# A change to a kernel

A Trainium2 kernel in raw Bass. Each change is traced through the code before it is run; then its result is given, and at the end why.

## The inputs

From the reference program:

~~~python
D_MODEL = 1024
BATCH = 1
SEQ = 256
DEPTH = 1
D_MIX = D_MODEL
ATTN_HEAD_DIM = 64
ATTN_HEADS = (D_MIX // 2) // ATTN_HEAD_DIM
ATTN_WIDTH = ATTN_HEADS * ATTN_HEAD_DIM
DILATED_PATTERNS = ((128, 1), (512, 4), (2048, 16))
ALIBI_MAX_BIAS = 8.0
HGRN_KEY_DIM = 128
HGRN_VAL_DIM = 128
HGRN_HEADS = (D_MIX - ATTN_WIDTH) // HGRN_VAL_DIM
HGRN_WIDTH = HGRN_HEADS * HGRN_VAL_DIM
HGRN_FDIM = HGRN_HEADS * HGRN_KEY_DIM
HGRN_CHUNK = 64
IN_SPLITS = (ATTN_WIDTH, ATTN_WIDTH, ATTN_WIDTH, HGRN_FDIM, HGRN_FDIM, HGRN_FDIM, HGRN_WIDTH, HGRN_WIDTH)
D_IN = 3 * ATTN_WIDTH + 3 * HGRN_FDIM + 2 * HGRN_WIDTH
N_EXPERTS = 16
CAPACITY_FACTOR = 2
D_FF_EXPERT = D_MODEL
NORM_EPS = 1e-6
NEG_INF = -1e30
HEAD_DIM = 64
D_RWKV = D_MODEL // 2
RWKV_HEADS = D_RWKV // HEAD_DIM
DECAY_LORA = 64
ICL_LORA = 64
GATE_LORA = 128
RWKV_GN_EPS = 64e-5
D_MOBA = D_MODEL // 2
MOBA_HEADS = D_MOBA // HEAD_DIM
MOBA_BLOCK = 256
MOBA_TOPK = 3
MOBA_Q_CHUNK = 32
D_SSM = D_MODEL // 2
def setup_inputs(seed=0):
    out = dict(first_inputs(seed))
    for name, value in second_inputs(seed + 1).items():
        if name != "x":
            out[name + "_2"] = value
    return out
def setup_inputs(seed=0):
    import zlib
    import numpy as np
    out = dict(_drawn_inputs(seed))
    spreads = {}
    factors = {'attn_q_norm_w': 5.498,
     'attn_k_norm_w': 5.786,
     'hgrn_lb_fwd': 4.572,
     'hgrn_lb_bwd': 6.532,
     'hgrn_out_norm_w': 3.288,
     'norm2_w': 2.838,
     'rwkv_w2_2': 5.016,
     'rwkv_a0_2': 8.0,
     'rwkv_k_k_2': 37.032,
     'rwkv_k_a_2': 5.346,
     'rwkv_ln_w_2': 34.56,
     'rwkv_ln_b_2': 64.0,
     'ssm_a_re_2': 200.0,
     'ssm_glu_b_2': 58.331,
     'gate_b_2': 4.498,
     'router_group_b_2': 19.154,
     'router_expert_b_2': 17.732,
     'ln2_b_2': 2.735,
     'ssm_a_im_2': 53.736,
     'ssm_b_re_2': 57.872,
     'ssm_b_im_2': 64.0,
     'ssm_c_re_2': 64.0,
     'ssm_c_im_2': 64.0,
     'ssm_log_dt_2': 46.176}
    for name, (base, spread) in spreads.items():
        noise = np.random.default_rng([zlib.crc32(name.encode()), seed]).standard_normal(out[name].shape)
        drawn = base * np.exp(spread * noise) if base else spread * noise
        out[name] = jnp.asarray(drawn.astype(out[name].dtype))
    for name, factor in factors.items():
        out[name] = (out[name] * factor).astype(out[name].dtype)
    return out
~~~

## The kernel

This version passes the check below. Parts that the changes do not touch are left out, as marked.

~~~python
from contextlib import ExitStack
import numpy as np
import concourse.bass as bass
from concourse import mybir
F32 = mybir.dt.float32
ALU = mybir.AluOpType
ACT = mybir.ActivationFunctionType
AXX = mybir.AxisListType.X
P = 128
SEQ = 256
NT = SEQ // P
DM = 1024
KD = DM // P
# ... lines 14 to 16 left out
E1, CAP, FF1 = 16, 32, 1024
# ... lines 18 to 69 left out
SHARED = {
# ... lines 71 to 76 left out
    "pu_out0": ("n1_rows", 2), "ssm_bT": ("n1_T", 4), "ssm_rotated": ("p1_out0", 6),
# ... lines 78 to 89 left out
    "rw_y2_out": ("hg_sd", 1), "rw_gn_sd": ("n2_squares", 4), "pn_out0": ("n2_sd", 1),
    "pt_out1": ("r_exp", 1), "mb_exp": ("r_gated_T", 4), "x2_turned": ("b2_turned", 4),
# ... lines 92 to 98 stand in the diff
    "m2_silu": ("rw_ms", 1), "m2_hid": ("rw_bonus", 1), "m2_y0": ("rw_cum_before", 1),
    "m2_added": ("rw_scaled", 1), "l2_mean": ("rw_T", 8), "l2_var": ("rw_products_out", 10),
# ... lines 101 to 105 left out
class Stage:
    def __init__(self, tensor=None, vector=None, scalar=None, gpsimd=None, sync=None, done=None, held=(),
                 mag=None, v=None, y=None, parts=None):
        self.parts = parts
        self.tensor, self.vector, self.scalar, self.gpsimd, self.sync = tensor, vector, scalar, gpsimd, sync
        self.done, self.held, self.mag, self.v, self.y = done, held, mag, v, y
# ... lines 112 to 117 left out
    return Stage(tensor=whole(tensor), vector=whole(vector), scalar=whole(scalar),
                 parts=(tensor, vector, scalar), **other)
def take_turns(eng, order, **named):
    programs = {letter: program(eng) for letter, program in named.items()}
    for which in order + "".join(letter * 99 for letter in named):
# ... lines 123 to 136 left out
    def take(self, name, n, top=False):
        order = list(enumerate(self.free_list))
        for j, (a, b) in reversed(order) if top else order:
            if b - a >= n:
                a = b - n if top else a
                self.free_list[j] = (self.free_list[j][0], a) if top else (a + n, b)
                self.held[name] = self.log[name] = (a, a + n)
                return self.tensor[:, a:a + n]
        raise MemoryError(f"{name} {n} {self.free_list} {self.held}")
# ... lines 146 to 159 left out
def two_blocks(nc, D, const_at, stop=99):
    ctx = ExitStack()
    sems = {}
    def inc(name):
        while name in SHARED:
            name = SHARED[name][0]
        if name not in sems:
            sems[name] = ctx.enter_context(nc.semaphore(name))
        return sems[name]
    def count(name, n):
        base, first = 0, name
        while name in SHARED:
            base += SHARED[name][1]
            name = SHARED[name][0]
        return inc(first), n + base
    with ctx:
# ... lines 176 to 179 left out
        cols = Columns(arena, SLOTS * UNIT, TOTAL)
# ... lines 181 to 216 left out
        ident = const("ident")
        begin = ctx.enter_context(nc.sbuf_tensor("begin", [1, E2 + 8], mybir.dt.int32))
        x_sb = cols.take("x", NT * DM).rearrange("p (t d) -> p t d", t=NT)
        def bank(b, n=512):
            return psum[:, b, 0:n]
        def banks(b, n):
            return psum[:, b:b + n, :].rearrange("p b n -> p (b n)")
# ... lines 224 to 241 left out
        U_B2 = U_E1 + UNITS_E1
        B2_SLOTS = 3
        b2_order = [n for n in e1_order[-6:] if n >= SLOTS - B2_SLOTS]
        OFF_SSM, OFF_MOBA, OFF_GATE = 3328, 1792, 3840
        b2 = [column_unit(D["w_in_2"], OFF_SSM, 512)]
# ... lines 247 to 252 left out
        U_SSM, U_RWKV, U_LORA, U_GLU, U_GATE, U_UP, U_OUT2 = (U_B2 + x for x in (0, 1, 4, 6, 9, 15, 18))
        U_MOBA = [U_B2 + x for x in (5, 7, 8)]
        U_END = U_B2 + len(b2)
        def slot_number(u):
            if u < U_E1:
                return u % A_SLOTS
            if u < U_B2:
                return e1_order[u - U_E1]
            return b2_order[(u - U_B2) % B2_SLOTS]
        def slot(u, k, n):
            return ring[slot_number(u)][:, 0:k * n].rearrange("p (k n) -> p k n", k=k)
# ... lines 264 to 266 left out
        def load_unit(sp, u, unit):
            src, k, n = unit
            before = [v for v in range(u) if slot_number(v) == slot_number(u)]
            if before:
                sp.wait_ge(*count("units_used", before[-1] + 1))
            sp.dma_start(slot(u, k, n), src).then_inc(inc(f"slot_loaded{slot_number(u)}"), 16)
        def load_inputs(sp):
            sp.dma_start(x_sb, D["x"].rearrange("(t p) d -> p t d", p=P)).then_inc(inc("x_loaded"), 16)
            sp.dma_start(const_sb[:, 0:STAYS], D["consts"][:, 0:STAYS]).then_inc(inc("first_loaded"), 16)
            sp.dma_start(vec_sb, D["vectors"][:, 0:n_vec]).then_inc(inc("first_loaded"), 16)
            load_unit(sp, 0, first_units[0])
            sp.dma_start(const_sb[:, STAYS:], D["consts"][:, STAYS:n_const]).then_inc(inc("const_loaded"), 16)
# ... lines 279 to 283 left out
        def rms_rows(tag, src, ready, out, scratch):
            ss, sd, rs = tiny(2), tiny(2), tiny(2)
            def scalar(act):
                act.wait_ge(*count(*ready))
                for t in range(NT):
                    act.activation(scratch, src[:, t], ACT.Square, accum_out=ss[:, t:t + 1])\
                       .then_inc(inc(tag + "_squares"), 1)
                    act.wait_ge(*count(tag + "_squares", t + 1))
                act.wait_ge(*count(tag + "_ms", 1))
                act.activation(sd, rs, ACT.Sqrt).then_inc(inc(tag + "_sd"), 1)
            def vector(dve):
                dve.wait_ge(*count(tag + "_squares", NT))
                dve.tensor_scalar(rs, ss, 1.0 / DM, RMS_EPS, ALU.mult, ALU.add).then_inc(inc(tag + "_ms"), 1)
                dve.wait_ge(*count(tag + "_sd", 1))
                dve.wait_ge(*count(*ready))
                vchain(dve)(dve.reciprocal(rs, sd))
                for t in range(NT):
                    dve.tensor_scalar(out[:, t], src[:, t], rs[:, t:t + 1], None, ALU.mult)\
                       .then_inc(inc(tag + "_rows"), 1)
            return Stage(scalar=scalar, vector=vector)
        def transpose_rows(tag, src, out, ready, weight=None):
            def tensor(pe):
                pe.wait_ge(*count("first_loaded", 32))
                pe.wait_ge(*count(*ready))
                for j in range(KD // 2):
                    for k in (2 * j, 2 * j + 1):
                        for t in range(NT):
                            mm = pe.transpose(bank(j)[:, (k % 2) * SEQ + t * P:(k % 2) * SEQ + (t + 1) * P],
                                              src[:, t, k * P:(k + 1) * P], ident)
                    mm.then_inc(inc(tag + "_turned"), 1)
            def vector(dve):
                dve.wait_ge(*count("first_loaded", 32))
                for j in range(KD // 2):
                    dve.wait_ge(*count(tag + "_turned", j + 1))
                    for k in (2 * j, 2 * j + 1):
                        src_ps = bank(j)[:, (k % 2) * SEQ:(k % 2 + 1) * SEQ]
                        if weight is None:
                            ins = dve.tensor_copy(out[:, k], src_ps)
                        else:
                            ins = dve.tensor_scalar(out[:, k], src_ps, weight[:, k:k + 1], None, ALU.mult)
                    ins.then_inc(inc(tag + "_T"), 1)
            return Stage(tensor=tensor, vector=vector)
# ... lines 326 to 333 left out
            return the_chain["a"]
        def gchain(pool):
# ... lines 336 to 342 stand in the diff
            def tensor(pe):
                pe.wait_ge(*count(*ready))
                for sem, n in after:
                    pe.wait_ge(*count(sem, n))
                finished = 0
                for j, (u, kind, sub, n, kt, out) in enumerate(jobs):
                    w = slot(u, kt, n)
                    unit_ready(pe, u)
                    if j >= n_places:
                        pe.wait_ge(*count(f"{tag}_out{(j - n_places) % lanes}", (j - n_places) // lanes + 1))
                    b = bank(places[j % n_places])
                    blocks = [(b[:, 0:n], None)] if kind == "tok" else \
# ... lines 355 to 360 stand in the diff
                            else:
                                mm = pe.matmul(o, w[:, k, c:c + P], lhs[:, k, :],
                                               start=(k == 0), stop=(k == kt - 1))
                            if finished:
                                mm.then_inc(inc("units_used"), 1)
                                finished = 0
                            if kind == "tok" and k == kt // 2 - 1 or kind == "T" and k == kt - 1 and c // P % 2 == 0:
                                yield
                    mm.then_inc(inc(tag + "_product"), 1)
                    finished = j + 1 == len(jobs) or jobs[j + 1][0] != u
                    if j + 1 < len(jobs):
                        yield
                pe.wait_ge(*count(tag + "_product", len(jobs)))
                pe.sem_inc(inc("units_used"), 1)
            def copies(eng, lane, copy):
                for j, (u, kind, sub, n, kt, out) in enumerate(jobs):
                    if j % lanes == lane:
                        eng.wait_ge(*count(tag + "_product", j + 1))
                        b = bank(places[j % n_places])
                        src = b[:, 0:n] if kind == "tok" else b.rearrange("p (e s) -> p e s", e=2)
                        copy(eng, out, src).then_inc(inc(f"{tag}_out{lane}"), 1)
                        yield
            return in_parts(tensor, lambda dve: copies(dve, 0, v_copy), lambda act: copies(act, 1, a_copy),
                         done=[(f"{tag}_out{n}", (len(jobs) + lanes - 1 - n) // lanes) for n in range(lanes)])
# ... lines 385 to 393 left out
        by_scalar = dict(lanes=1, v_copy=lambda act, out, src: act.activation(out, src, ACT.Copy))
        jobs = [(3 + u, "tok", t, 512, KD, qkv[:, t, 512 * u:512 * u + 512]) for u in range(3) for t in range(NT)]
        proj1 = project("p1", hT, ("n1_T", KD // 2), jobs, after=[("hg_sigmoids", 6)], places=(3,), **by_scalar)
        jobs = [(6 + u, "tok", t, 512, KD, ig[:, t, 512 * u:512 * u + 512]) for u in range(2) for t in range(NT)]
        proj2 = project("p2", hT, ("n1_T", KD // 2), jobs, after=[*proj1.done, ("hg_low", 1)], places=(3, 2), **by_scalar)
        def attention(tag, src, inputs_done, out, mask, norm, banks_free=(), qkT=None, out_banks=(7, 7), second_free=()):
# ... lines 400 to 554 left out
            def vector(dve):
                if norm:
                    yield from prepare(dve)
                yield from softmax(dve)
# ... lines 559 to 562 left out
        def hgrn():
# ... lines 564 to 612 left out
                pe.sem_inc(inc("units_used"), 1)
# ... lines 614 to 685 left out
            def levels(dve):
                step = vchain(dve)
                dve.wait_ge(*count("const_loaded", 32))
                for l in range(7):
                    n = 1 << l
                    for half, number in halves(l):
                        dve.wait_ge(*count("hg_level", number))
                        part = slice(half * (512 >> l), (half + 1) * (512 >> l))
# ... lines 694 to 724 left out
            def rows(dve):
# ... lines 726 to 740 left out
                for sem, n in proj2.done:
# ... lines 742 to 780 left out
            def products(pe):
# ... lines 782 to 791 left out
                for sem, n in proj2.done:
                    pe.wait_ge(*count(sem, n))
                for j in range(2):
                    for c in (2 * j, 2 * j + 1):
                        for t in range(NT):
                            mm = pe.transpose(bank(2 + j)[:, (c % 2) * SEQ + t * P:(c % 2) * SEQ + (t + 1) * P],
                                              o_sb[:, t, c * P:(c + 1) * P], ident)
                    mm.then_inc(inc("hg_turned"), 1)
                    yield
            return Stage(tensor=project_gates, parts=((level_products, products), (bounds, gates, levels, spots, rows),
# ... lines 802 to 804 left out
                     "hg_low", "hg_near", "hg_o", "hg_score")
        cols.release("mixT")
# ... lines 807 to 813 stand in the diff
        ones_row = hid_T = before_router2
        gated, crossed = h2[:, 0], h2[:, 1]
        gated_T = ring[6][:, 0:1024].rearrange("p (g s) -> p g s", g=4)
        gated_T2 = ring[6][:, 1024:2048].rearrange("p (g s) -> p g s", g=4)
        y_of_four = ring[6][:, 2048:3072]
        xin = xin.rearrange("p (e k c) -> p e k c", e=E1, k=KD)
        FIRST = 4
        def out_and_route():
            aff = tiny(NT * E1).rearrange("p (t e) -> p t e", t=NT)
            squares, ms, sd, rs = tiny(4), tiny(NT), tiny(NT), tiny(NT)
            nmax, total, best, slot_of = tiny(NT), tiny(NT), tiny(8), tiny(NT * E1)
            wr = w_router.rearrange("p (k e) -> p k e", k=KD)
            logits = [bank(4, E1), bank(0, E1)]
# ... lines 827 to 858 left out
            def tensor(pe):
# ... lines 860 to 867 left out
                def route(t, ks):
                    pe.wait_ge(*count("n2_T", 2 * t + ks[-1] // 4 + 1))
# ... lines 870 to 881 left out
                pe.sem_inc(inc("units_used"), 2)
# ... lines 883 to 902 left out
            def gather(pe, k, o, slots):
                for t in range(NT):
                    by_four = h2[:, t].rearrange("p (h q j) -> p h j q", h=2, j=4)
# ... lines 906 to 918 left out
            def turn_gated(pe, n):
                src = (gated, crossed)[n // 2].rearrange("p (t c) -> p t c", t=NT)
# ... lines 921 to 955 left out
            def vector(dve):
                step = vchain(dve)
                def add_out(t, c):
                    dve.wait_ge(*count("o1_product", 2 * t + c + 1))
                    part = x_sb[:, t, 512 * c:512 * (c + 1)]
                    dve.tensor_tensor(part, part, bank(2 * t + c), ALU.add).then_inc(inc("o1_out0"), 1)
# ... lines 962 to 988 left out
                dve.tensor_tensor(aff, aff, along(total, E1, 2), ALU.mult).then_inc(inc("r_aff"), 1)
# ... lines 990 to 997 left out
                dve.tensor_tensor(place[0:E1], place[0:E1], picked[0:E1], ALU.mult).then_inc(inc("r_slots"), 1)
# ... lines 999 to 1016 left out
            def gpsimd(pool):
# ... lines 1018 to 1021 left out
                for h in range(2):
                    for e in range(2):
                        c = slice(CAP * e, CAP * e + CAP)
                        last = pool.tensor_tensor(o[:, :, 1 - h, c], i[:, :, h, c], along(w[:, :, h, e], CAP, 2), ALU.mult)
                last.then_inc(inc("r_gated_crossed"), 1)
            return Stage(tensor=tensor, vector=vector, scalar=scalar, gpsimd=gpsimd,
                         parts=(gather_other, take_other, turn_gated, copy_gated, gate, project_first, weights_first))
        routing = out_and_route()
# ... lines 1030 to 1036 stand in the diff
            beside = {0: range(0, 3), 1: range(3, 6), 2: range(6, KD)}
            def sync(sp):
                for e in range(E1):
                    for j, (name, half) in enumerate(weights):
# ... lines 1041 to 1043 left out
                        if U_E1 + 4 <= u < U_E1 + 8:
                            sp.wait_ge(*count("hg_out", 2))
                            sp.wait_ge(*count("da_out", HEADS // 2))
# ... lines 1047 to 1064 stand in the diff
                    for which, (ps, sem) in enumerate(((gate_ps, "e1_gate"), (up_ps, "e1_up"))):
                        for half in range(2):
                            if e == 0 and which == 0:
                                pe.wait_ge(*count("r_xin", half + 1))
                            unit_ready(pe, u + 2 * which + half)
# ... lines 1070 to 1081 stand in the diff
                        gather_other(pe, k)
                    if e == 3:
                        pe.wait_ge(*count("r_xin", 2 + KD))
# ... lines 1085 to 1102 stand in the diff
                                               w[:, j, 512 * n:512 * n + 512],
                                               start=(half == 0 and j == 0), stop=(half == 1 and j == 3))
                        mm.then_inc(inc("units_used" if half == 0 else "e1_down"), 1)
                    if e == 3:
                        turn_gated(pe, 3)
                    if e % 4 == 3:
                        pe.wait_ge(*count("e1_down", e + 1))
                        pe.sem_inc(inc("units_used"), 1)
                        combine(e // 4)
# ... lines 1112 to 1118 stand in the diff
                    act.wait_ge(*count("e1_turned", e + 1))
                    act.activation(hid_T, turned_ps[:, 0:256], ACT.Copy).then_inc(inc("e1_hid_T"), 1)
                    if e == 3:
                        copy_gated(act, 3)
                    if e == GIVEN_UP // 6:
# ... lines 1124 to 1145 stand in the diff
        moe1 = experts1()
        cols.release("slot7", "slot8", "slot9")
# ... lines 1148 to 1156 left out
            def scalar(act):
                act.wait_ge(*count("first_loaded", 32))
                act.activation(v["dt"], vec["log_dt"], ACT.Exp).then_inc(inc("ssm_dt"), 1)
                act.wait_ge(*count("ssm_half", 1))
                act.activation(v["s"], v["half"], ACT.Sin)
                act.activation(v["c"], v["t0"], ACT.Sin).then_inc(inc("ssm_sines"), 1)
# ... lines 1163 to 1182 left out
                step(dve.tensor_scalar(v["half"], v["y"], 0.5, 1.5707963, ALU.mult, ALU.min))
                step(dve.tensor_scalar(v["half"], v["half"], -1.5707963, None, ALU.max))
# ... lines 1185 to 1208 left out
        def ssm_tables():
            v = ssm_par.v
            cos3, sin3 = ssm_cos, ssm_sin
            def scalar(act):
                act.wait_ge(*count("units_used", U_E1 + GIVEN_UP))
                act.wait_ge(*count("r_gated_turned", 4))
                act.dma_start(bc_sb, D["ssm_bc"]).then_inc(inc("ssm_bc_loaded"), 16)
            def gpsimd(pool):
                step = gchain(pool)
                pool.wait_ge(*count("ssm_params", 1))
                pool.wait_ge(*count("units_used", U_E1 + GIVEN_UP))
# ... lines 1220 to 1267 left out
        def load_block2(sp):
            for n, unit in enumerate(b2):
                if n == B2_SLOTS:
                    sp.wait_ge(*count("r_gated_T", 4))
                    sp.dma_start(const_sb[:, STAYS:], D["consts"][:, STAYS:n_const]).then_inc(inc("const_again"), 16)
                    sp.wait_ge(*count("e1_down", E1))
                    sp.dma_start(w_router2, D["w_router_2"].rearrange("(k p) e -> p k e", p=P)).then_inc(inc("late_loaded"), 16)
# ... lines 1275 to 1290 stand in the diff
            ts = cols.take("ssm_t", 1024, top=True).rearrange("p (r s) -> p r s", r=2)
            pr = cols.take("ssm_p", 2048, top=True).rearrange("p (r s) -> p r s", r=4)
# ... lines 1293 to 1297 left out
            def tensor(pe):
                pe.wait_ge(*count("ssm_tables", 1))
                pe.wait_ge(*count("pu_out0", 1))
                pe.wait_ge(*count("pu_out1", 1))
                for r, src in enumerate((bb_re, bb_im)):
                    for q in range(4):
                        mm = pe.transpose(bank(r)[:, q * P:(q + 1) * P], src[:, q * P:(q + 1) * P], ident)
                    mm.then_inc(inc("ssm_b_turned"), 1)
                pe.wait_ge(*count("ssm_bT", 1))
                def drive(s):
                    if s >= 2:
                        pe.wait_ge(*count("ssm_rotated", s - 1))
# ... lines 1310 to 1336 left out
            def vector(dve):
# ... lines 1338 to 1341 left out
                dve.tensor_copy(bT.rearrange("p r q s -> p (r q s)"), banks(0, 2)).then_inc(inc("ssm_bT"), 1)
# ... lines 1343 to 1346 left out
                for s in range(HB):
# ... lines 1348 to 1358 left out
                    dve.tensor_tensor(ts_[:, 1], re, sn, ALU.mult).then_inc(inc("ssm_rotated"), 1)
# ... lines 1360 to 1362 left out
                    for r in range(2):
                        for i in range(2):
                            tile = 2 * s + i
                            part = x[:, r, i]
# ... lines 1367 to 1380 left out
            def scalar(act):
                inner = ts.rearrange("p r s -> p (r s)")
                act.wait_ge(*count("ssm_gelu_inner", 1))
                act.activation(inner, inner, ACT.Sigmoid, scale=float(2 * np.sqrt(2 / np.pi))).then_inc(inc("ssm_gelu_sigmoid"), 1)
            def gpsimd(pool):
                for s in range(HB):
# ... lines 1387 to 1394 left out
                    pool.tensor_tensor(pr[:, 3], x[:, 1], c, ALU.mult).then_inc(inc("ssm_products"), 1)
# ... lines 1396 to 1402 left out
        def glu_gate():
            def scalar(act):
                for sem, n in glu_proj.done:
                    act.wait_ge(*count(sem, n))
                for c in range(4):
                    ins = act.activation(zg[:, 4 + c], zg[:, 4 + c], ACT.Sigmoid, bias=vec["glu_b"][:, 4 + c:5 + c])
                ins.then_inc(inc("glu_sigmoid"), 1)
            def vector(dve):
                for sem, n in glu_proj.done:
                    dve.wait_ge(*count(sem, n))
                dve.wait_ge(*count("glu_sigmoid", 1))
                for c in range(4):
                    ins = dve.scalar_tensor_tensor(ycT[:, c], zg[:, c], vec["glu_b"][:, c:c + 1], zg[:, 4 + c],
                                                   ALU.add, ALU.mult)
                ins.then_inc(inc("glu_out"), 1)
            return Stage(vector=vector, scalar=scalar)
# ... lines 1419 to 1421 left out
        jobs = [(U_MOBA[c], "tok", t, 512, KD, qkv2[:, t, 512 * c:512 * (c + 1)]) for c in range(3) for t in range(NT)]
        gates = half_ring[:, 6144:12288].rearrange("p (c s) -> p c s", c=3 * KD)
        gate_jobs = [(U_GATE + c, "T", s, 512, KD, 4 * c + 2 * s) for c in range(6) for s in range(2)]
        jobs += gate_jobs[0:4]
        def copy_or_gate(act, out, src):
            if not isinstance(out, int):
                return act.activation(out, src, ACT.Copy)
            for e in range(2):
# ... lines 1430 to 1437 stand in the diff
            gn = take("gn", 2 * HW)
            rv = {n: gn[:, HW * j:HW * j + HW] for j, n in enumerate(("gn_w", "gn_b"))}
# ... lines 1440 to 1444 left out
            rv |= {n: more_rows[:, HW * j:HW * j + HW] for j, n in enumerate(("k_k", "k_a", "r_k"))}
# ... lines 1446 to 1467 left out
            y_sb = tok("y")
            ysq = xv
            flat4 = lambda a: a.rearrange("p t g s -> p (t g) s")
            both, after, eye = const("before_upto"), const("after"), const("eye64")
# ... lines 1472 to 1476 left out
            def scalar(act):
                act.wait_ge(*count("ssm_gelu_inner", 1))
                act.dma_start(first_rows, row_source("mu", "a0")).then_inc(inc("rw_rows_loaded"), 16)
                act.dma_start(wa, D["lora_wa"]).then_inc(inc("rw_lora_loaded"), 16)
                act.dma_start(wg, D["lora_g"]).then_inc(inc("rw_lora_loaded"), 16)
# ... lines 1482 to 1485 left out
                act.activation(lz[:, 1], lz[:, 1], ACT.Sigmoid).then_inc(inc("rw_lora_act"), 1)
# ... lines 1487 to 1489 left out
                act.activation(flat(gg), banks(4, 2), ACT.Copy).then_inc(inc("rw_gate"), 1)
                for n, a in enumerate((ld, aa)):
                    act.wait_ge(*count("rw_pre", n + 1))
                    act.activation(flat(a), flat(a), ACT.Sigmoid).then_inc(inc("rw_post"), 1)
# ... lines 1494 to 1499 left out
                act.activation(flat(e1), banks(0, 2), ACT.Exp).then_inc(inc("rw_exp"), 1)
                act.activation(flat(e2), banks(0, 2), ACT.Exp, scale=-1.0).then_inc(inc("rw_exp"), 1)
# ... lines 1502 to 1525 left out
            def tensor(pe):
# ... lines 1527 to 1552 left out
                for j in range(8):
                    src, half = (kk, r_, aa, k_)[j // 2], j % 2
# ... lines 1555 to 1562 left out
                for j in range(10):
# ... lines 1564 to 1566 left out
                    if j < 8:
                        src, t, par = (bT, kT)[j // 4], j // 2 % 2, j % 2
# ... lines 1569 to 1653 left out
            def vector(dve):
# ... lines 1655 to 1703 left out
                for j in range(8):
                    dve.wait_ge(*count("rw_turned", j + 1))
                    which, half = j // 2, j % 2
                    src = bank(2 + j % 4).rearrange("p (q s) -> p q s", q=2)
# ... lines 1708 to 1796 left out
        def merge():
            branches = ((2, ycT, ("glu_out", 1)), (0, yaT, ("rw_out", 2)), (1, ybT, ("mb_out", 4)))
            jobs = [(place, b, y, ready, j) for place, (b, y, ready) in enumerate(branches) for j in range(KD // 2)]
# ... lines 1800 to 1821 left out
                pe.sem_inc(inc("units_used"), 1)
            def vector(dve):
                for sem, n in proj_gates_tail.done + proj_qkv2.done:
                    dve.wait_ge(*count(sem, n))
                g3 = gates.rearrange("p (b d) s -> p b d s", b=3)
                for i, (place, b, y, ready, j) in enumerate(jobs):
                    two_tiles = slice(2 * j, 2 * j + 2)
                    g = g3[:, b, two_tiles]
                    dve.wait_ge(*count("mg_products", i + 1))
                    dve.tensor_tensor(g, g, bank(2 + i % 2).rearrange("p (e s) -> p e s", e=2), ALU.mult)\
                       .then_inc(inc("mg_out"), 1)
                    dve.wait_ge(*count("mg_out", i + 1))
                    if place == 1:
                        dve.tensor_tensor(g, g, g3[:, 2, two_tiles], ALU.add).then_inc(inc("mg_two"), 1)
                    if place == 2:
                        dve.wait_ge(*count("mg_two", j + 1))
                        dve.tensor_tensor(mergedT[:, two_tiles], g, g3[:, 0, two_tiles], ALU.add).then_inc(inc("mg_T"), 1)
                    yield
# ... lines 1840 to 1850 left out
            def vector(dve):
                step = vchain(dve)
                dve.wait_ge(*count(*ready))
                step(dve.tensor_reduce(mean, x_sb, AXX, ALU.add))
                dve.tensor_scalar(mean, mean, -1.0 / DM, None, ALU.mult).then_inc(inc(tag + "_mean"), 1)
                dve.wait_ge(*count(tag + "_ss", NT))
                dve.tensor_scalar(ss, ss, 1.0 / DM, LN_EPS, ALU.mult, ALU.add).then_inc(inc(tag + "_var"), 1)
                dve.wait_ge(*count(tag + "_sd", 1))
                step(dve.reciprocal(sd, sd))
                for t in range(NT):
                    last = dve.tensor_scalar(x_sb[:, t], x_sb[:, t], mean[:, t:t + 1], sd[:, t:t + 1], ALU.add, ALU.mult)
                step(last)
                dve.wait_ge(*count("ln_rows_loaded", 80))
                step(dve.tensor_tensor(x_sb, x_sb, along(ln_rows[w], NT, 1), ALU.mult))
                dve.tensor_tensor(x_sb, x_sb, along(ln_rows[b], NT, 1), ALU.add).then_inc(inc(tag + "_out"), 1)
            def scalar(act):
                act.wait_ge(*count(tag + "_mean", 1))
                for t in range(NT):
                    act.activation(squares, x_sb[:, t], ACT.Square, bias=mean[:, t:t + 1], accum_out=ss[:, t:t + 1])\
                       .then_inc(inc(tag + "_ss"), 1)
                    act.wait_ge(*count(tag + "_ss", t + 1))
                act.wait_ge(*count(tag + "_var", 1))
                act.activation(sd, ss, ACT.Sqrt).then_inc(inc(tag + "_sd"), 1)
# ... lines 1874 to 1882 left out
        def out_and_norm():
# ... lines 1884 to 1936 left out
                pe.sem_inc(inc("units_used"), 1)
# ... lines 1938 to 1940 left out
            def scalar(act):
                act.activation(unread, ident[:, 0:1], ACT.Sqrt)
                for t in range(NT):
                    for half in range(2):
                        act.wait_ge(*count("x2_turned", 2 * t + half + 1))
                        act.activation(x3T[:, 4 * half:4 * half + 4, t * P:(t + 1) * P],
                                       turned[2 * t + half].rearrange("p (k s) -> p k s", k=4), ACT.Copy).then_inc(inc("x2_T"), 1)
                    act.wait_ge(*count("l1_var", t + 1))
                    act.activation(sd[:, t:t + 1], ms[:, t:t + 1], ACT.Sqrt).then_inc(inc("l1_sd"), 1)
            def vector(dve):
# ... lines 1951 to 1955 left out
                def add_out(t, c):
                    dve.wait_ge(*count("o2_product", 2 * t + c + 1))
                    part = x_sb[:, t, 512 * c:512 * (c + 1)]
# ... lines 1959 to 1964 left out
                    dve.tensor_scalar(ms[:, t:t + 1], mean_var[t][:, 1:2], LN_EPS, None, ALU.add).then_inc(inc("l1_var"), 1)
# ... lines 1966 to 2042 left out
            def scalar(act):
                act.wait_ge(*count("r2_gmax", 1))
                for t in range(NT):
                    ins = act.activation(eg[:, t], lg[:, t, 0:NG], ACT.Exp, bias=gmax[:, t:t + 1], accum_out=gsum[:, t:t + 1])
                ins.then_inc(inc("r2_group"), 1)
                act.wait_ge(*count("r2_emax", 1))
                for t in range(NT):
                    ins = act.activation(weight2[:, t], em[:, t], ACT.Exp, bias=emax[:, t:t + 1])
                ins.then_inc(inc("r2_exp"), 1)
                for k in range(KD):
                    act.wait_ge(*count("r2_gathered", k + 1))
                    act.activation(sorted_T[:, k, 0:NSLOT], bank(k % 4), ACT.Identity, scale=late["ln1_w_by_eight"][:, k:k + 1],
                                   bias=late["ln1_b_by_eight"][:, k:k + 1]).then_inc(inc("r2_sorted"), 1)
# ... lines 2056 to 2144 left out
            def scalar(self, act):
                act.activation(self.unread, ident[:, 0:1], ACT.Sqrt)
                for t in range(NT):
                    act.wait_ge(*count("l2_var", t + 1))
                    act.activation(self.sd[:, t:t + 1], self.ms[:, t:t + 1], ACT.Sqrt).then_inc(inc("l2_sd"), 1)
# ... lines 2150 to 2163 left out
        def experts2():
# ... lines 2165 to 2170 left out
            hid = [cols.take(f"m2_hid{j}", FF2) for j in range(2)]
            picked = [cols.take(f"m2_picked{j}", NT * 2 * ROOM) for j in range(2)]
            turned = [cols.take(f"m2_turned{j}", 512) for j in range(2)]
            y_sb = cols.take("m2_y", DM)
            in_ps, turned_ps, y_ps = bank(4), bank(5), banks(6, 2)
            def load(sp, q, pair):
                for b, e in ((2 * q, 2 * pair), (2 * q + 1, 2 * pair + 1)):
                    for j, name in enumerate(("expert_w_gate_2", "expert_w_up_2")):
                        src = D[name][bass.ds(e, 1)].rearrange("o d n -> (o d) n")
                        sp.dma_start(buf[b][:, 2048 * j:2048 * (j + 1)], src.rearrange("(p k) n -> p (k n)", p=P))\
                          .then_inc(inc(f"m2_in_loaded{q}"), 16)
            def load_down(sp, q, pair):
                for b, e in ((2 * q, 2 * pair), (2 * q + 1, 2 * pair + 1)):
                    src = D["expert_w_down_2"][bass.ds(e, 1)].rearrange("o d n -> (o d) n")
# ... lines 2185 to 2341 left out
        def store(sp):
            for t in range(NT):
                for n in range(2):
                    c = slice(512 * n, 512 * n + 512)
                    sp.wait_ge(*count("l2_out", 2 * t + n + 1))
                    sp.dma_start(D["out"][t * P:(t + 1) * P, c], x_sb[:, t, c]).then_inc(inc("out_stored"), 16)
# ... lines 2348 to 2404 left out
        def _(act):
# ... lines 2406 to 2413 left out
            take_turns(act, "cch" + "tc" + "th" + "tch" + "ttttt", c=proj2.parts[1],
                       t=lambda act: exps1, h=hgrn_outputs)
# ... lines 2416 to 2421 stand in the diff
            next(copies_beside)
            ssm_scan.scalar(act)
# ... lines 2424 to 2426 left out
            copies_tail = proj_gates_tail.parts[1](act)
# ... lines 2428 to 2442 left out
def kernel(**inputs):
# ... lines 2444 to 2493 left out
    D = {n: nc.dram_tensor("in_" + n, v.shape, F32, kind="ExternalInput").ap() for n, v in arrays.items()}
    D["out"] = nc.dram_tensor("out", (SEQ, DM), F32, kind="ExternalOutput").ap()
# ... lines 2496 to 2498 left out
~~~

## The check

Each version is built for the chip and then run in the instruction-level simulator with its race detector on. The run must end, and the outputs must be finite and agree with the reference within bounds. A version can fail by a data race, a semaphore race, a deadlock, NaN or inf, wrong values, a read of memory that it has not written, or a refusal by the build. The simulator fills memory that was never written with NaN and refuses most reads of bytes that still belong to an earlier tile.

## Change 1, to the kernel above

~~~diff
--- before.py
+++ after.py
@@ -92,7 +92,7 @@
     "r2_logits": ("pu_product", 2), "r2_er_turned": ("ssm_b_turned", 2), "r2_before": ("ssm_driven", 8),
     "r2_turned_back": ("pr_product", 7), "r2_gathered": ("ssm_emitted", 8), "m2_in": ("pm_product", 10),
     "m2_turned": ("pg_product", 4), "m2_down": ("rw_lora_out", 3), "m2_combined": ("rw_cum", 1),
-    "l1_mean": ("b2_T", 4), "l1_var": ("pu_out0", 1), "l1_out": ("ssm_bT", 1), "x2_T": ("ssm_rotated", 8),
+    "l1_mean": ("b2_T", 2), "l1_var": ("pu_out0", 1), "l1_out": ("ssm_bT", 1), "x2_T": ("ssm_rotated", 8),
     "r2_gmax": ("ssm_scanned", 8), "r2_emax": ("ssm_y", 4), "r2_chosen": ("ssm_gelu_inner", 1),
     "r2_ranks": ("ssm_gelu", 1), "r2_begin": ("pg_out0", 2), "r2_numbers": ("glu_out", 1),
     "r2_picks": ("rw_lora", 1), "r2_done": ("rw_pre", 2), "m2_equal": ("rw_decay", 1),
@@ -336,7 +336,7 @@
             if "g" not in the_chain:
                 the_chain["g"] = Chain(pool, "gpsimd_step")
             return the_chain["g"]
-        def project(tag, lhs, ready, jobs, lanes=2, v_copy=None, a_copy=None, after=(), places=(0, 1, 2, 3)):
+        def project(tag, lhs, ready, jobs, lanes=2, v_copy=None, a_copy=None, after=(), places=(0, 1, 2, 3), by_k=None):
             n_places = len(places)
             v_copy = v_copy or (lambda dve, out, src: dve.tensor_copy(out, src))
             a_copy = a_copy or (lambda act, out, src: act.activation(out, src, ACT.Copy))
@@ -355,6 +355,8 @@
                         [(b[:, e * SEQ:(e + 1) * SEQ], (2 * sub + e) * P) for e in range(2)]
                     for o, c in blocks:
                         for k in range(kt):
+                            if by_k and j == 0 and c == 0 and k % 2 == 0:
+                                pe.wait_ge(*count(*by_k(k)))
                             if kind == "tok":
                                 mm = pe.matmul(o, lhs[:, k, sub * P:(sub + 1) * P], w[:, k, :],
                                                start=(k == 0), stop=(k == kt - 1))
@@ -807,7 +809,7 @@
         h2 = rest_of_const.take("h2", NT * DM).rearrange("p (t d) -> p t d", t=NT)
         chosen = rest_of_const.take("chosen", NT * E1 * CAP)
         xin = cols.take("xin", E1 * KD * CAP)
-        hid = cols.take("e1_hid", 512)
+        hid = cols.take("e1_hid", 512)[:, 0:256]
         ring += [cols.take(f"slot{n}", UNIT) for n in (6, 7, 8, 9)]
         x2_T = xin[:, 2048:4096].rearrange("p (k s) -> p k s", k=KD)
         work, picked, place = (xin[:, 1024 + SEQ * n:1024 + SEQ * (n + 1)] for n in range(3))
@@ -1030,7 +1032,8 @@
         def experts1():
             y_sb = y_of_four
             hid_T4 = hid_T.rearrange("p (c n m) -> p c n m", c=4, n=2)
-            gate_ps, up_ps, turned_ps, y_ps = bank(0)[0:64], bank(1)[0:64], bank(2), banks(3, 2)
+            gate_ps, up_ps, turned_ps, y_ps = bank(0, 256), bank(1, 256), bank(2), banks(3, 2)
+            QUARTERS = (0, 2, 1, 3)
             gather_other, take_other, turn_gated, copy_gated, gate_all = routing.parts[0:5]
             weights = [("w_expert_gate", 0), ("w_expert_gate", 1), ("w_expert_up", 0), ("w_expert_up", 1),
                        ("w_expert_down", 0), ("w_expert_down", 1)]
@@ -1047,18 +1050,20 @@
                         before = [v for v in range(u) if slot_number(v) == slot_number(u)]
                         if before:
                             sp.wait_ge(*count("units_used", before[-1] + 1))
-                        src = D[name][e, 512 * half:512 * half + 512, :]
-                        sp.dma_start(slot(u, 4, DM), src.rearrange("(p k) n -> p k n", p=P))\
-                          .then_inc(inc(f"slot_loaded{slot_number(u)}"), 16)
+                        src = D[name][e, 512 * half:512 * half + 512, :].rearrange("(p k) n -> p k n", p=P)
+                        for ks in ((slice(0, 4),) if u < U_B2 - 1 else (slice(0, 2), slice(2, 4))):
+                            sp.dma_start(slot(u, 4, DM)[:, ks], src[:, ks]).then_inc(inc(f"slot_loaded{slot_number(u)}"), 16)
             def tensor(pe):
                 def combine(g):
                     pe.wait_ge(*count("r_gated_T", 4))
-                    pe.wait_ge(*count("e1_y", g + 1))
                     for j in range(4):
+                        n, t = j // 2, j % 2
+                        if t == 0:
+                            pe.wait_ge(*count(("e1_y", "e1_y1")[n], g + 1))
                         if 4 * g + j >= 2:
                             pe.wait_ge(*count("e1_added", 4 * g + j - 1))
-                        pe.matmul(bank(5 + j % 2), (gated_T, gated_T2)[j % 2][:, g, (j // 2) * P:(j // 2 + 1) * P],
-                                  y_sb[:, 512 * (j % 2):512 * (j % 2) + 512], start=True, stop=True)\
+                        pe.matmul(bank(5 + j % 2), (gated_T, gated_T2)[n][:, g, t * P:(t + 1) * P],
+                                  y_sb[:, 512 * n:512 * n + 512], start=True, stop=True)\
                           .then_inc(inc("e1_combined"), 1)
                 for e in range(E1):
                     u = U_E1 + 6 * e
@@ -1070,12 +1075,12 @@
                             w = slot(u + 2 * which + half, 4, DM)
                             for j in range(4):
                                 k = 4 * half + j
-                                for n in range(2):
-                                    mm = pe.matmul(ps[32 * n:32 * n + 32], xin[:, e, k], w[:, j, 512 * n:512 * n + 512],
+                                for c, n in enumerate(QUARTERS):
+                                    mm = pe.matmul(ps[32 * c:32 * c + 32], xin[:, e, k], w[:, j, 256 * n:256 * n + 256],
                                                    start=(k == 0), stop=(k == KD - 1))
-                                    if k == 0 and n == 0 and (which or e % 4):
+                                    if k == 0 and c == 0 and (which or e % 4):
                                         mm.then_inc(inc("units_used"), 1)
-                                    if k == 3 and n == 1:
+                                    if k == 3 and c == 3:
                                         mm.then_inc(inc("units_used"), 1)
                         mm.then_inc(inc(sem), 1)
                     for k in beside.get(e, ()):
@@ -1085,18 +1090,21 @@
                         for n in range(3):
                             turn_gated(pe, n)
                     pe.wait_ge(*count("e1_hid", e + 1))
-                    by_four = hid[0:64].rearrange("p (q j) -> p j q", j=4)
+                    by_four = hid.rearrange("p (q j) -> p j q", j=4)
                     for c in range(4):
-                        mm = pe.matmul(turned_ps[:, 64 * c:64 * c + 64], by_four[:, c], ident[0:64, 0:64],
-                                       start=True, stop=True)
-                        if c == 0:
-                            mm.then_inc(inc("units_used"), 1)
+                        for r in (slice(0, 64), slice(64, 128)):
+                            mm = pe.matmul(turned_ps[r, 64 * c:64 * c + 64], by_four[r, c], ident[r, r], start=True, stop=True)
+                            if c == 0 and r.start == 0:
+                                mm.then_inc(inc("units_used"), 1)
                     mm.then_inc(inc("e1_turned"), 1)
                     pe.wait_ge(*count("e1_hid_T", e + 1))
                     for half in range(2):
                         unit_ready(pe, u + 4 + half)
                         w = slot(u + 4 + half, 4, DM)
                         for j in range(4):
+                            if u + 4 + half == U_B2 - 1 and j == 2:
+                                pe.wait_ge(*count(f"slot_loaded{slot_number(U_B2 - 1)}", 16 + 16 * sum(
+                                    slot_number(v) == slot_number(U_B2 - 1) for v in range(U_B2))))
                             for n in range(2):
                                 at = 32 * ((e + 2 * n) % 4)
                                 mm = pe.matmul(y_ps[at:at + 32, 512 * n:512 * n + 512], hid_T4[:, j, half],
@@ -1112,7 +1120,7 @@
             def scalar(act):
                 for e in range(E1):
                     act.wait_ge(*count("e1_gate", e + 1))
-                    act.activation(hid[0:64], gate_ps, ACT.Sigmoid).then_inc(inc("e1_sigmoid"), 1)
+                    act.activation(hid, gate_ps, ACT.Sigmoid).then_inc(inc("e1_sigmoid"), 1)
                     if e == 3:
                         for n in range(3):
                             copy_gated(act, n)
@@ -1124,22 +1132,24 @@
                         ssm_tab.scalar(act)
                     if e % 4 == 3:
                         act.wait_ge(*count("e1_down", e + 1))
-                        act.activation(y_sb, y_ps, ACT.Copy).then_inc(inc("e1_y"), 1)
+                        act.activation(y_sb[:, 0:512], y_ps[:, 0:512], ACT.Copy).then_inc(inc("e1_y"), 1)
             def vector(dve):
                 for e in range(E1):
                     dve.wait_ge(*count("e1_sigmoid", e + 1))
-                    dve.tensor_tensor(hid[0:64], hid[0:64], gate_ps, ALU.mult).then_inc(inc("e1_silu"), 1)
+                    dve.tensor_tensor(hid, hid, gate_ps, ALU.mult).then_inc(inc("e1_silu"), 1)
                     dve.wait_ge(*count("e1_silu", e + 1))
                     dve.wait_ge(*count("e1_up", e + 1))
-                    dve.tensor_tensor(hid[0:64], hid[0:64], up_ps, ALU.mult).then_inc(inc("e1_hid"), 1)
+                    dve.tensor_tensor(hid, hid, up_ps, ALU.mult).then_inc(inc("e1_hid"), 1)
                     for k in beside.get(e, ()):
                         take_other(dve, k)
                     if e == 2:
                         gate_all(dve)
                     if e % 4 == 3:
+                        dve.wait_ge(*count("e1_down", e + 1))
+                        dve.tensor_copy(y_sb[:, 512:1024], y_ps[:, 512:1024]).then_inc(inc("e1_y1"), 1)
                         for j in range(4):
                             dve.wait_ge(*count("e1_combined", e - 3 + j + 1))
-                            part = x_sb[:, j // 2, 512 * (j % 2):512 * (j % 2) + 512]
+                            part = x_sb[:, j % 2, 512 * (j // 2):512 * (j // 2) + 512]
                             dve.tensor_tensor(part, part, bank(5 + j % 2), ALU.add).then_inc(inc("e1_added"), 1)
             return Stage(tensor=tensor, vector=vector, scalar=scalar, sync=sync,
                          held=("e1_hid", "slot6", "xin"))
@@ -1275,16 +1285,38 @@
                     sp.dma_start(late_sb, D["vectors"][:, n_vec:]).then_inc(inc("late_loaded"), 16)
                 load_unit(sp, U_B2 + n, unit)
         x1T = cols.take("x1T", KD * SEQ).rearrange("p (k s) -> p k s", k=KD)
-        turn3 = transpose_rows("b2", x_sb, x1T, ("e1_added", E1))
+        def turn_x1():
+            def tensor(pe):
+                for j in range(KD // 2):
+                    pe.wait_ge(*count("e1_added", E1 - 2 + 2 * (j // 2)))
+                    for k in (2 * j, 2 * j + 1):
+                        for t in range(NT):
+                            mm = pe.transpose(bank(j)[:, (k % 2) * SEQ + t * P:(k % 2) * SEQ + (t + 1) * P],
+                                              x_sb[:, t, k * P:(k + 1) * P], ident)
+                    mm.then_inc(inc("b2_turned"), 1)
+            def vector(dve):
+                for j in (0, 2):
+                    dve.wait_ge(*count("b2_turned", j + 1))
+                    dve.tensor_copy(x1T[:, 2 * j:2 * j + 2], bank(j).rearrange("p (k s) -> p k s", k=2))\
+                       .then_inc(inc("b2_T"), 1)
+            def scalar(act):
+                for j in (1, 3):
+                    act.wait_ge(*count("b2_turned", j + 1))
+                    act.activation(x1T[:, 2 * j:2 * j + 2], bank(j).rearrange("p (k s) -> p k s", k=2), ACT.Copy)\
+                       .then_inc(inc("b2_T1"), 1)
+            def copied(k):
+                return (("b2_T", "b2_T1")[k // 2 % 2], k // 4 + 1)
+            return Stage(tensor=tensor, vector=vector, scalar=scalar, done=copied)
+        turn3 = turn_x1()
         uT = cols.take("uT", 4 * SEQ, top=True).rearrange("p (c s) -> p c s", c=4)
-        proj_u = project("pu", x1T, ("b2_T", KD // 2),
-                         [(U_SSM, "T", s, 512, KD, uT[:, 2 * s:2 * s + 2]) for s in range(2)])
+        proj_u = project("pu", x1T, ("b2_T", 1),
+                         [(U_SSM, "T", s, 512, KD, uT[:, 2 * s:2 * s + 2]) for s in range(2)], places=(4, 5), by_k=turn3.done)
         half_ring = arena[:, 0:(SLOTS - B2_SLOTS) * UNIT]
         rkv = half_ring[:, 0:3072].rearrange("p (t c) -> p t c", t=NT)
         lora_z = cols.take("lora_z", 2 * (SEQ + 1)).rearrange("p (e s) -> p e s", e=2)
         jobs = [(U_RWKV + c, "tok", t, 512, KD, rkv[:, t, 512 * c:512 * (c + 1)]) for c in range(3) for t in range(NT)]
         jobs += [(U_LORA, "T", 0, 256, KD, lora_z[:, :, 1:SEQ + 1])]
-        proj_rkv = project("pr", x1T, ("b2_T", KD // 2), jobs, places=(6, 7), **by_scalar)
+        proj_rkv = project("pr", x1T, ("b2_T", 2), jobs, places=(6, 7), **by_scalar)
         def ssm():
             bT = cols.take("bT", 1024, top=True).rearrange("p (r q s) -> p r q s", r=2, q=4)
             xs = [cols.take(f"ssm_x{j}", 1024, top=True).rearrange("p (r s) -> p r s", r=2) for j in range(2)]
@@ -1430,8 +1462,8 @@
                 ins = act.activation(gates[:, out + e], src[:, e], ACT.Sigmoid, bias=vec["gate_b"][:, out + e:out + e + 1])
             return ins
         beside = dict(lanes=1, v_copy=copy_or_gate)
-        proj_qkv2 = project("pm", x1T, ("b2_T", KD // 2), jobs, after=proj_rkv.done, places=(6, 7), **beside)
-        proj_gates_tail = project("pn", x1T, ("b2_T", KD // 2), gate_jobs[4:], after=proj_qkv2.done, places=(7,), **beside)
+        proj_qkv2 = project("pm", x1T, ("b2_T", 2), jobs, after=proj_rkv.done, places=(6, 7), **beside)
+        proj_gates_tail = project("pn", x1T, ("b2_T", 2), gate_jobs[4:], after=proj_qkv2.done, places=(7,), **beside)
         def rwkv():
             take = lambda n, w, top=False: cols.take("rw_" + n, w, top)
             tok = lambda n, top=False: take(n, 1024, top).rearrange("p (t c) -> p t c", t=NT)
@@ -2416,6 +2448,7 @@
             routing.scalar(act)
             moe1.scalar(act)
             act.wait_ge(*count("ssm_tables", 1))
+            turn3.scalar(act)
             proj_u.scalar(act)
             proj_rkv.vector(act)
             copies_beside = proj_qkv2.parts[1](act)
~~~

### Trace

1. Hunks in order.
- `SHARED`: `l1_mean` base on `b2_T` goes 4 to 2.
- `project`: new `by_k` waits for job 0.
- `hid`: 512 columns taken, 256 kept.
- `experts1` PSUM: `gate_ps`, `up_ps` become 128 x 256 in banks 0 and 1; `QUARTERS` added.
- Sync: unit `U_B2 - 1` is loaded by two DMAs on one `slot_loaded` semaphore.
- `combine`: order becomes n outer, t inner, with a new semaphore `e1_y1`.
- Gate/up matmuls: four column tiles. Turning: two 64 x 64 tiles per c. Down: extra wait at j == 2 for the last unit.
- ACT and DVE: full `hid`; the `y_ps` copy is split between bank 3 (ACT) and bank 4 (DVE); `part` is reindexed.
- `turn_x1` replaces `transpose_rows`, with semaphores `b2_T` (DVE) and `b2_T1` (ACT); `pu` moves to banks 4, 5; `pr`, `pm`, `pn` wait `b2_T` 2.
- ACT program: `turn3.scalar(act)` added.

2. `SHARED`. The DVE loop `for j in (0, 2)` increments `b2_T` twice, so base 2 for `l1_mean` is right. `b2_turned` still gets four increments, so `x2_turned` with base 4 holds. Closed.

3. Gate/up layout. For c = 0,1,2,3 the weight columns are 0:256, 512:768, 256:512, 768:1024, put at partitions 0, 32, 64, 96. Each output is 32 x 256 fp32, 1 KiB in one bank. Do four interleaved groups in one bank spoil each other through `start=(k == 0)`? The Trainium skill's PSUM page limits the clearing to the bank x the quadrants written, and each c owns one quadrant. Closed. All 128 partitions are written before `activation(hid, gate_ps, ...)`.

4. Turning. `by_four = hid.rearrange("p (q j) -> p j q", j=4)` has q of 64. Rows 0:64 hold columns 0:256 (half 0) and 512:768 (half 1); the output at partitions 0:64 is q = 0..63 with columns (half, m). Rows 64:128 hold 256:512 and 768:1024, which are q = 64..127 of each half, written at partitions 64:128. The down weight is `"(p k) n -> p k n"` over 512 rows, so row 4p + k matches f = 512*half + 4q + j, and `hid_T4[:, j, half]` is correct. Operands and `ident[r, r]` start at the same partition, 0 or 64. Could the two row tiles collide in bank 2? They write disjoint quadrants; the measured collision in the PSUM material is per bank x quadrant, so this is at most a small residual risk.

5. `units_used` counts. The (k 0, c 0), (k 3, c 3), first turned, and half 0 increments are one for one with the old ones; `r.start == 0` keeps the turned one single. The `e1_turned` increment goes on c = 3, r = 64:128, a matmul without another increment. Closed.

6. Combine. Old n = j % 2, t = j // 2; new n = j // 2, t = j % 2, in the matmul and in `x_sb[:, j % 2, 512 * (j // 2):...]` alike. Group 0: j = 0, 1 read `y_sb` 0:512 after `e1_y` 1; j = 2 waits `e1_y1` 1 and `e1_added` 1. Group 3: j = 3 waits `e1_added` 14. The next group's writes to banks 3 and 4 come after `combine`, which waited for both copies. ACT on bank 3 and DVE on bank 4 do not share a bank. DVE waits `e1_down` before `e1_combined`, and `e1_down` needs `e1_hid` and `e1_hid_T`, both produced earlier. No cycle.

7. `turn_x1`. j = 0, 1 wait `e1_added` 14, at which point both row tiles of columns 0:512 are final; k = 0..3 lie there. j = 2, 3 wait 16. Banks 0 to 3 were drained: PE waited on `e1_hid`, `e1_hid_T` and `e1_y`. Copies take banks 0, 2 on DVE and 1, 3 on ACT.

8. `by_k`. k = 0: `b2_T` 1; k = 2: `b2_T1` 1; k = 4: `b2_T` 2; k = 6: `b2_T1` 2. These match the copied k pairs. Job 0 has c = 0 in its first block, so PE has seen all four copies before block 2, and later projections queued behind it on PE inherit that. Bank 4 was released by `e1_y1`, bank 5 by `e1_added` 16. `ssm` waits both `pu_out` lanes before later use. ACT now produces `b2_T1` after its `ssm_tables` wait; the DVE program order is left out, so a cycle there cannot be shown.

9. Semaphore number. Two names are added (`e1_y1`, `b2_T1`). The total is in omitted lines and cannot be formed.

10. The split load. For u = `U_B2 - 1`, `ks` takes `slice(0, 2)` and `slice(2, 4)`, so SP issues two DMAs back to back, each `.then_inc(inc(f"slot_loaded{...}"), 16)`, with nothing between them. Let m be the number of units below `U_B2` in that slot. Before them the semaphore stands at 16(m - 1), since `load_unit` and this loop wait on `units_used` before reloading a slot. After both it is 16(m + 1). The j == 2 wait is `16 + 16 * sum(...)` = 16(m + 1), the full total, and is sound.

11. The earlier wait is `unit_ready(pe, u + 4 + half)`; its body is left out. The added 16 over 16m implies it waits for 16m, and it is not changed. Is 16m met only by the first DMA? The DMA page says completion is not FIFO per issuing engine, each of up to 16 engines posts its own +1, and two DMAs in flight on one semaphore can pass a wait meant for the first before it has landed. Here increments of columns 2:4 can fill 16m while part of columns 0:2 is still missing, and PE then reads `w[:, 0]` and `w[:, 1]`. No line orders the second DMA behind the first or behind PE's wait. Printed multi-DMA waits such as `first_loaded` 32 for two DMAs and `units_used` gating of slot reloads do not have this form. The suspicion stays open as a fault.

12. Later use of that slot. If a block 2 unit shares it, `unit_ready` would also be short by 16, since the extra increment is not in a per-unit count. `e1_order` is left out, so this is only possible.

13. Weighing. Layout, PSUM, `x1T` and count changes close. The intermediate wait on a semaphore with two unordered DMA increments in flight does not. It is a wait that different increments can meet, present on every schedule, though a checker that treats one queue's DMAs as ordered would let it through. The forecast is a semaphore race on `slot_loaded` of the last expert unit.

Verdict before the run: it fails with a semaphore race (chance of passing: 36 in 100).

### Result

The version failed with a semaphore race.

~~~text
SemaphoreRace: PE (I-2848) waits for semaphore $102 slot_loaded0 >= 288, which can be met by SP (I-270) (incremented it to 288) and also by SP (I-271) (incremented it to 304): on hardware the wait may pass after either.
~~~

## Trying a fix

Step 11 found this: PE I-2848 waits in `unit_ready` for `slot_loaded0` 288, while SP I-270 and I-271 are the split load's two unordered DMAs. The second needs its own count; `late_loaded` can follow it, since both its DMAs wait for `e1_down` at `E1`.

~~~diff
--- before.py
+++ after.py
@@ -93,4 +93,5 @@
     "r2_turned_back": ("pr_product", 7), "r2_gathered": ("ssm_emitted", 8), "m2_in": ("pm_product", 10),
     "m2_turned": ("pg_product", 4), "m2_down": ("rw_lora_out", 3), "m2_combined": ("rw_cum", 1),
+    "late_loaded": ("e1_tail_loaded", 16),
     "l1_mean": ("b2_T", 2), "l1_var": ("pu_out0", 1), "l1_out": ("ssm_bT", 1), "x2_T": ("ssm_rotated", 8),
     "r2_gmax": ("ssm_scanned", 8), "r2_emax": ("ssm_y", 4), "r2_chosen": ("ssm_gelu_inner", 1),
@@ -1053,5 +1054,6 @@
                         src = D[name][e, 512 * half:512 * half + 512, :].rearrange("(p k) n -> p k n", p=P)
                         for ks in ((slice(0, 4),) if u < U_B2 - 1 else (slice(0, 2), slice(2, 4))):
-                            sp.dma_start(slot(u, 4, DM)[:, ks], src[:, ks]).then_inc(inc(f"slot_loaded{slot_number(u)}"), 16)
+                            landed = "e1_tail_loaded" if ks.start else f"slot_loaded{slot_number(u)}"
+                            sp.dma_start(slot(u, 4, DM)[:, ks], src[:, ks]).then_inc(inc(landed), 16)
             def tensor(pe):
                 def combine(g):
@@ -1104,6 +1106,5 @@
                         for j in range(4):
                             if u + 4 + half == U_B2 - 1 and j == 2:
-                                pe.wait_ge(*count(f"slot_loaded{slot_number(U_B2 - 1)}", 16 + 16 * sum(
-                                    slot_number(v) == slot_number(U_B2 - 1) for v in range(U_B2))))
+                                pe.wait_ge(*count("e1_tail_loaded", 16))
                             for n in range(2):
                                 at = 32 * ((e + 2 * n) % 4)
~~~

The 288 wait can now be met only by the first DMA, and the j == 2 wait only by the second. The `late_loaded` increments follow `e1_down` at `E1`, which follows that wait, and `count` adds their base of 16. Sharing likely keeps the semaphore total unchanged. Remaining risks are left-out `SHARED` entries, left-out waits that still expect four `b2_T` increments, and a fault elsewhere in this large change that the first one hid. Chance of passing: 77 in 100.

The patched version passed the check.

The patched version was not run on a chip. The patch cures the fault and keeps the split and the early start on columns 0:2. Placing `late_loaded` on `e1_tail_loaded` plays no part in removing the race. That it leaves the semaphore total unchanged was a guess at left-out `SHARED` lines, and the pass does not settle it.

## Why change 1 failed

The Trainium skill's DMA page gives the rule: when two DMAs in flight share one semaphore, the later one's engine increments can fill the count that a wait expects from the earlier one. When two DMAs increment one semaphore and a wait counts only one of them, the other's increment is safe only if it is ordered after the wait or after the increments that the wait counted; here it was neither. Before the change each unit was one DMA, and a slot's reload waited on `units_used`.

A chip could be harmed too: PE could read `w[:, 0]` or `w[:, 1]` in the down matmuls before all of columns 0:2 had landed (not run on a chip).

The trace in hindsight. Step 11 decided it, on the unordered pair found in step 10; 16m = 288 gives m = 18, and step 10's total 16(m + 1) = 304 agrees with the message. Step 11 inferred the wait for 16m although the body of `unit_ready` is left out; the message confirms the count. The patched version's pass settles the doubt on the row tiles in step 4, for the check only, and the doubts on a cycle in step 8 and the semaphore number in step 9. Step 12's possible second fault, a surplus 16 for block 2 units in that slot, did not exist: the message names slot 0, and `b2_order` keeps only slots `n >= SLOTS - B2_SLOTS`, which is above 0 because `half_ring`, the columns below those slots, is used up to column 12288.

To carry over. When two DMAs can be in flight together, such as the halves of a split load, check whether both increment one semaphore and a wait names the intermediate value; only the full total is safe while both are in flight.
